# A change to a kernel

A Trainium2 kernel in raw Bass. Each change is traced through the code before it is run; then its result is given, and at the end why.

## The inputs

From the reference program:

~~~python
D_MODEL = 1024
BATCH = 1
SEQ = 1024
DEPTH = 2
GRID_W = 64
CTX_LEN = 256
HEAD_DIM = 64
GROUP_HEADS = 4
GROUP_WIDTH = GROUP_HEADS * HEAD_DIM
N_MIXERS = 4
MIX_WIDTH = N_MIXERS * GROUP_WIDTH
KV_HEADS = 2
KV_GROUPS = GROUP_HEADS // KV_HEADS
KV_WIDTH = KV_HEADS * HEAD_DIM
GDN_CONV = 3
GDN_CHUNK = 64
HGRN_CHUNK = 16
Q_BLOCK = 128
WINDOW = 128
ROPE_THETA = 10000.0
D_FF = 2816
FFN_CONV = 3
N_MOD = 6
EPS = 1e-6
NEG = -1e30
F32 = jnp.float32
IN_SIZES = (
    3 * GROUP_WIDTH,
    GROUP_WIDTH,
    2 * GROUP_HEADS,
    2 * GROUP_HEADS,
    GROUP_WIDTH,
    2 * KV_WIDTH,
    GROUP_WIDTH,
    2 * KV_WIDTH,
    GROUP_WIDTH,
    2 * GROUP_WIDTH,
    GROUP_WIDTH,
    GROUP_WIDTH,
)
IN_WIDTH = sum(IN_SIZES)
kernel_name = 'hybrid_parallel_heads_dit_block'
_drawn_inputs = setup_inputs
def setup_inputs(seed: int = 0) -> dict:
    key = jax.random.key(seed)
    ks = jax.random.split(key, 25)
    def normal(k, shape, scale):
        return jax.random.normal(k, shape, F32) * scale
    def gain(k, shape):
        return 1.0 + 0.05 * jax.random.normal(k, shape, F32)
    dt = jnp.exp(jax.random.uniform(ks[14], (DEPTH, 2, GROUP_HEADS), F32, math.log(1e-3), math.log(1e-1)))
    return {
        'x': normal(ks[0], (BATCH, SEQ, D_MODEL), 1.0),
        'c': normal(ks[1], (BATCH, D_MODEL), 1.0),
        'ctx': normal(ks[2], (BATCH, CTX_LEN, D_MODEL), 1.0),
        'c_ctx': normal(ks[3], (D_MODEL,), 1.0),
        'ada_w': normal(ks[4], (DEPTH, D_MODEL, N_MOD * D_MODEL), D_MODEL ** -0.5),
        'ada_b': normal(ks[5], (DEPTH, N_MOD * D_MODEL), 0.02),
        'norm_pre_mix': gain(ks[6], (DEPTH, D_MODEL)),
        'norm_post_mix': gain(ks[7], (DEPTH, D_MODEL)),
        'norm_pre_ffn': gain(ks[8], (DEPTH, D_MODEL)),
        'norm_post_ffn': gain(ks[9], (DEPTH, D_MODEL)),
        'w_in': normal(ks[10], (DEPTH, D_MODEL, IN_WIDTH), D_MODEL ** -0.5),
        'w_out': normal(ks[11], (DEPTH, MIX_WIDTH, D_MODEL), MIX_WIDTH ** -0.5),
        'gdn_conv_w': normal(ks[12], (DEPTH, GDN_CONV, 3 * GROUP_WIDTH), GDN_CONV ** -0.5),
        'gdn_a_log': jnp.log(jax.random.uniform(ks[13], (DEPTH, 2, GROUP_HEADS), F32, 1.0, 16.0)),
        'gdn_dt_bias': dt + jnp.log(-jnp.expm1(-dt)),
        'gdn_norm': gain(ks[15], (DEPTH, HEAD_DIM)),
        'attn_q_norm': gain(ks[16], (DEPTH, HEAD_DIM)),
        'attn_k_norm': gain(ks[17], (DEPTH, HEAD_DIM)),
        'swa_sink': normal(ks[18], (DEPTH, GROUP_HEADS), 0.5),
        'hgrn_lb_raw': normal(ks[19], (DEPTH, 2, GROUP_WIDTH), 0.5),
        'hgrn_norm': gain(ks[20], (DEPTH, HEAD_DIM)),
        'ffn_w_up': normal(ks[21], (DEPTH, D_MODEL, 2 * D_FF), D_MODEL ** -0.5),
        'ffn_conv_w': normal(ks[22], (DEPTH, FFN_CONV, 2 * D_FF), FFN_CONV ** -0.5),
        'ffn_conv_b': normal(ks[23], (DEPTH, 2 * D_FF), 0.02),
        'ffn_w_down': normal(ks[24], (DEPTH, D_FF, D_MODEL), D_FF ** -0.5),
    }
def setup_inputs(seed=0):
    import zlib
    import numpy as np
    out = dict(_drawn_inputs(seed))
    spreads = {}
    factors = {'gdn_norm': 2.953,
     'attn_q_norm': 8.0,
     'attn_k_norm': 8.0,
     'swa_sink': 59.076,
     'hgrn_lb_raw': 7.213,
     'hgrn_norm': 2.904,
     'ffn_conv_b': 4.096}
    for name, (base, spread) in spreads.items():
        noise = np.random.default_rng([zlib.crc32(name.encode()), seed]).standard_normal(out[name].shape)
        drawn = base * np.exp(spread * noise) if base else spread * noise
        out[name] = jnp.asarray(drawn.astype(out[name].dtype))
    for name, factor in factors.items():
        out[name] = (out[name] * factor).astype(out[name].dtype)
    return out
~~~

## The kernel

This version passes the check below. Parts that the changes do not touch are left out, as marked.

~~~python
from contextlib import ExitStack
import numpy as np
import concourse.bass as bass
from concourse import mybir
ALU = mybir.AluOpType
ACT = mybir.ActivationFunctionType
F32 = mybir.dt.float32
F32R = mybir.dt.float32r
U32 = mybir.dt.uint32
BF16 = mybir.dt.bfloat16
AX_X = mybir.AxisListType.X
P = 128
D_MODEL = 1024
SEQ = 1024
CTX = 256
T = SEQ + CTX
DEPTH = 2
HD = 64
H = 4
KD = D_MODEL // P
NT = T // P
# ... lines 22 to 33 left out
N_IN = 27
# ... lines 35 to 49 left out
V_SINK = V_LB + DEPTH * 4
# ... lines 51 to 103 left out
class Chip:
    def __init__(self, nc):
        self.nc = nc
        self.count = 0
# ... lines 108 to 113 left out
    def sb(self, stack, name, shape, dt=F32, side=None):
        return stack.enter_context(self.nc.sbuf_tensor(f"{name}_{self.count}", shape, dt, side=side))
    def twin(self, stack, name, shape):
        whole = self.sb(stack, name, shape)
        offset = self.nc.sbuf_base - 4 * int(np.prod(shape[1:]))
        return whole, self.nc.alloc_sbuf_tensor_at(f"{name}_rest_{self.count}", shape, F32R, offset=offset)
    def banks(self, stack, name, n):
        return stack.enter_context(self.nc.psum_tensor(f"{name}_{self.count}", [P, n * 512], F32))
    def sem(self, stack, name):
        return stack.enter_context(self.nc.semaphore(f"{name}_{self.count}"))
    def sems(self, stack, name, n):
        return [self.sem(stack, f"{name}{i}") for i in range(n)]
    def mark(self, name):
        if name not in self.lent:
            if len(self.lent) == len(self.marks):
                self.marks.append(Mark(self.sem(self.whole, f"mark{len(self.marks)}")))
            self.lent[name] = self.marks[len(self.lent)]
        return self.lent[name]
# ... lines 132 to 143 left out
        self.sem, self.base = sem, 0
    def at(self, n):
        return self.base + n
def load_phase(k, a):
    with k.phase() as st:
        own_a, vecs_dve, diff_act, own_v = (k.sem(st, s) for s in ("own_a", "vecs_dve", "diff_act", "own_v"))
        vecs_in, x_in = k.sem(st, "vecs_in"), k.sem(st, "x_in")
        with k.nc.Block() as block:
# ... lines 152 to 162 left out
            def _(act):
# ... lines 164 to 166 left out
                for l in range(DEPTH):
                    act.activation(k.all_sink[:, l], k.all_vecs[:, l, V_SINK:V_SINK + H], ACT.Copy,
                                   scale=-float(HD ** 0.5))
# ... lines 170 to 220 left out
    act.activation(out, sums, ACT.Ln, scale=1.0 / width, bias=k.eps[:, 0:1]).then_inc(own, 1)
    act.wait_ge(own, 1)
    act.sem_inc(own, -1)
    act.activation(out, out, ACT.Exp, scale=-0.5).then_inc(own, 1)
    act.wait_ge(own, 1)
    act.sem_inc(own, -1)
class Norm:
    def __init__(self, k, st, n, m_shift, m_scale, sq, acc, r, ps, spill=None, ada=None):
# ... lines 229 to 236 left out
        self.cond_done, self.ada_done, self.rows_done, self.turned = (
            k.mark(s) for s in ("ada_cond", "ada_done", "ada_rows", "ada_turned"))
# ... lines 239 to 291 left out
    def rest(self, eng, t, ready):
        k, n = self.k, self.n
        eng.tensor_tensor(k.lo[:, t, 0:n], k.h[:, t, 0:n], k.hi[:, t, 0:n].bitcast(F32), ALU.subtract)\
            .then_inc(ready, 1)
    def vector(self, dve, between):
# ... lines 297 to 333 left out
        def scale(t):
            dve.tensor_tensor(k.h[:, t, 0:n], k.xT[:, t, 0:n], self.ps[:, 0:n], ALU.mult).then_inc(self.scaled, 1)
        def rest(t):
            dve.wait_ge(self.hi_dve, 1)
            dve.sem_inc(self.hi_dve, -1)
            self.rest(dve, t, self.odd_pe)
# ... lines 340 to 394 left out
def input_projection_phase(k, a, layer):
    with k.phase() as st:
# ... lines 397 to 399 left out
        out = k.sb(st, "rows", [P, 2, T])
# ... lines 401 to 417 left out
        if layer == 0:
            early = k.h[:, :, :].rearrange("p t n -> p (t n)").rearrange("p (i c) -> p i c", c=2 * D_MODEL)
            late = ada_w[:, :, :, :].rearrange("p s n c -> p s (n c)")
            extra = k.banks(st, "ada_sums", 2)
# ... lines 422 to 659 left out
        for m, count in ((sq_done, 2), (sum_done, 2 * segments), (ln_done, 3), (root_done, 3), (gain_done, 0 if z_loaded else 2), (gated_done, 2),
                         (closed, 2)):
# ... lines 662 to 740 left out
def gdn_mixer_phase(k, qkv, bg_rows, out, with_ctx):
    with k.phase() as st:
# ... lines 743 to 753 left out
        last = [bg_rows[:, 2 * P * d:2 * P * (d + 1)].rearrange("q (r a f) -> q r a f", r=2, a=2) for d in range(2)]
# ... lines 755 to 763 left out
        after = k.sb(st, "after", [P, 2, NT, H])
# ... lines 765 to 840 left out
        with k.nc.Block() as block:
            @block.tensor
            def _(pe):
# ... lines 844 to 1069 left out
                def outputs_from_chunk(b, s, d):
# ... lines 1071 to 1079 left out
                    for a in both:
                        for p in both:
                            at = 2 * P * d + P * a + HD * r
                            mm = pe.matmul(O[half[p], at:at + HD], vn[d][half[r], p, a, :],
                                           attn[d][b % 3][half[r], 2 * a + p, :], start=False, stop=True,
                                           skip_group_check=True)
# ... lines 1086 to 1146 left out
            def _(act):
# ... lines 1148 to 1209 left out
                def key_solve(i):
# ... lines 1211 to 1215 left out
                    act.activation(wtn[:, :, :, :].rearrange("q d a t -> q (d a t)"), DT[:, :], ACT.Copy,
                                   scale=-1.0).then_inc(w_copied.sem, 1)
# ... lines 1218 to 1497 left out
def hgrn_mixer_phase(k, o, with_ctx):
    with k.phase() as st:
# ... lines 1500 to 1514 left out
        turned = [k.banks(st, f"turn{s}", 1) for s in range(2)]
        both = range(2)
        half = [slice(0, HD), slice(HD, P)]
        blocks = NT if with_ctx else SEQ // P
# ... lines 1519 to 1555 left out
        index = {e: m for m, e in enumerate(events)}
# ... lines 1557 to 1599 left out
        with k.nc.Block() as block:
# ... lines 1601 to 1615 left out
            def _(act):
                def gates(a, d):
# ... lines 1618 to 1620 left out
                    act.activation(kk[:, a, d, :], raw[:, d, :], ACT.Sigmoid, scale=-1.0).then_inc(sig_done.sem, 1)
# ... lines 1622 to 1676 left out
            def _(dve):
                def rows(a):
                    for d in both:
                        u = 2 * d + a
                        one_less = k.lb[:, 4 + u:5 + u]
                        dve.wait_ge(sig_done.sem, sig_done.at(2 * a + d + 1))
                        dve.tensor_scalar(kk[:, a, d, :], kk[:, a, d, :], one_less, None, ALU.mult)
                        dve.tensor_scalar(f[:, u, :], f[:, u, :], one_less, k.lb[:, u:u + 1], ALU.mult, ALU.add)\
                            .then_inc(rows_done.sem, 1)
# ... lines 1686 to 1799 left out
            def _(pool):
                def scale(a, l, g):
# ... lines 1802 to 1826 left out
            def _(pe):
# ... lines 1828 to 1880 left out
                def within_chunks(a, g):
# ... lines 1882 to 1885 left out
                    for c in range(c0, c0 + w):
                        for r in both:
                            for p in both:
                                at = 512 * r + HD * (c - c0)
                                mm = pe.matmul(place[half[p], at:at + HD], vt[half[r], a, c, half[p]],
                                               attn[half[r], a, p, c, :], start=(c == c0), stop=False,
                                               skip_group_check=True)
# ... lines 1893 to 1952 left out
        for m, count in ((sig_done, 4), (rows_done, 4), (clear_done, 1), (masks_done, 1), (zero_done, 1),
                         (diag_in, 4), (started, 2), (queries_scaled, 24), (diag_done, 2 * len(widths)), (diag_read, 2 * len(widths)),
                         (step_done, 24), (lv_done, 24), (dve_merged, 20), (act_merged, 4), (turn_done, 18),
                         (turn_taken, 18), (add_done, 8), (tots_done, 12), (chunk_part, 4), (gathered, 24), (out_done, 4), (out_added, 4), (wide_done, 2)):
# ... lines 1957 to 1964 left out
class DeltaQueriesAhead:
# ... lines 1966 to 1969 left out
    def load(self, eng):
        k = self.k
        for j in range(2):
            eng.dma_start(k.oT[:, j, :], k.rows[T_GDN[j]]).then_inc(k.delta_ahead[j].sem, 16)
        eng.dma_start(self.raw, k.rows[T_BETA][0:HD]).then_inc(k.gates_ahead.sem, 16)
    def rope(self, dve, n, i):
# ... lines 1976 to 1979 left out
        elif (n, i) == (2, 4):
            dve.wait_ge(k.minus_ahead.sem, k.minus_ahead.at(1))
            dve.tensor_tensor(soft, soft, lin, ALU.subtract).then_inc(k.less_ahead.sem, 1)
# ... lines 1983 to 1993 left out
    def gates(self, act, n, i):
        k = self.k
        if (n, i) == (1, 3):
            act.wait_ge(k.gates_ahead.sem, k.gates_ahead.at(16))
            act.activation(self.lin[self.used], self.raw[self.used], ACT.Copy, scale=-1.0).then_inc(k.lin_ahead.sem, 1)
# ... lines 1999 to 2002 left out
        elif (n, i) == (3, 3):
            act.wait_ge(k.less_ahead.sem, k.less_ahead.at(1))
            act.activation(self.soft[self.used], self.soft[self.used], ACT.Exp).then_inc(k.exp_ahead.sem, 1)
# ... lines 2006 to 2008 left out
        elif (n, i) == (6, 3):
            act.wait_ge(k.sum_ahead.sem, k.sum_ahead.at(1))
            act.activation(self.raw[0:2 * H], self.lin[0:2 * H], ACT.Exp, scale=-1.0).then_inc(k.beta_ahead.sem, 1)
    def close(self):
        k = self.k
        k.gates_ahead.base += 16
        k.lin_ahead.base += 2
# ... lines 2016 to 2022 stand in the diff
        self.k, self.tiles, self.x, self.swapped, self.v = k, tiles, x, swapped, v
    def load(self, eng, tail=None):
        k = self.k
        for j in range(3):
            rows = k.rows[self.tiles[j]]
            if tail is not None and j == 2:
                tail.copies(eng)
# ... lines 2030 to 2036 stand in the diff
    def rope(self, dve, n, i):
        k, j = self.k, n - 2
        if not 0 <= j < 3:
# ... lines 2040 to 2049 left out
        elif i == 8:
            dve.wait_ge(k.sin_ahead.sem, k.sin_ahead.at(j + 1))
            dve.wait_ge(k.cos_ahead.sem, k.cos_ahead.at(j + 1))
            dve.tensor_tensor(x, x, swapped, ALU.add).then_inc(k.roped_ahead.sem, 1)
# ... lines 2054 to 2062 left out
def attention_rows_phase(k, rows, normed, extra, QA, QB, KA, KB, VO):
    with k.phase() as st:
# ... lines 2065 to 2078 left out
        ready = roped if normed else k.roped_ahead
        hi_pool = k.mark("hi_pool")
        def wait_rounded(eng, e, g):
            if e:
                eng.wait_ge(hi_pool.sem, hi_pool.at(1 + g))
            else:
                eng.wait_ge(hi_done.sem, hi_done.at(3 + 2 * e + g))
        with k.nc.Block() as block:
            @block.sync
            def _(sp):
                if normed:
                    rows.load_values(sp)
                for g in range(2):
                    sp.wait_ge(hi_done.sem, hi_done.at(1 + g))
                    sp.dma_start(KB[own_rows[g], g, :].bitcast(F32), KA[own_rows[g], g, :].bitcast(F32)).then_inc(dup_in.sem, 16)
                for e in range(1 if normed else 2):
                    for g in range(2):
                        wait_rounded(sp, e, g)
                        sp.dma_start(QA[far_rows[g], 2 * g + e, :].bitcast(F32),
                                     QA[own_rows[g], 2 * g + e, :].bitcast(F32)).then_inc(dup_in.sem, 16)
                sp.wait_ge(dup_in.sem, dup_in.at(4 * 16 if normed else 6 * 16))
            @block.scalar
            def _(act):
# ... lines 2102 to 2106 left out
                def factor(j):
# ... lines 2108 to 2111 left out
                    act.activation(r[j], r[j], ACT.Exp, scale=-0.5).then_inc(root_done.sem, 1)
                def values():
                    act.wait_ge(vt_done.sem, vt_done.at(1))
                    for g in range(2):
                        act.activation(VO[:, g, :, 0:HD],
                                       ps[1][:, 0:T].rearrange("p (c f) -> p c f", f=P)[:, :, HD * g:HD * (g + 1)],
                                       ACT.Copy).then_inc(vo_done.sem, 1)
                def context(j):
                    act.wait_ge(sq_done.sem, sq_done.at(j + 1))
                    act.activation(x[j][:, SEQ:T], x[j][:, SEQ:T], ACT.Copy, scale=k.vec(gains[j])).then_inc(context_done.sem, 1)
# ... lines 2122 to 2132 left out
                for g in range(2):
                    act.activation(KA[own_rows[g], g, :], x[0][own_rows[g], :], ACT.Copy).then_inc(hi_done.sem, 1)
                act.wait_ge(ready.sem, ready.at(2))
                for g in range(2):
                    act.activation(QA[own_rows[g], 2 * g, :], x[1][own_rows[g], :], ACT.Copy).then_inc(hi_done.sem, 1)
                values()
            @block.vector
            def _(dve):
# ... lines 2141 to 2158 left out
                def rest_of_keys():
                    for g in range(2):
                        dve.wait_ge(hi_done.sem, hi_done.at(g + 1))
                        dve.tensor_tensor(KA[far_rows[g], g, :], x[0][own_rows[g], :],
                                          KA[own_rows[g], g, :].bitcast(F32), ALU.subtract).then_inc(lo_dve.sem, 1)
                def rest_of_queries(e):
                    for g in range(2):
                        wait_rounded(dve, e, g)
                        dve.tensor_tensor(QB[own_rows[g], 2 * g + e, :], x[1 + e][own_rows[g], :],
                                          QA[own_rows[g], 2 * g + e, :].bitcast(F32), ALU.subtract).then_inc(lo_dve.sem, 1)
# ... lines 2169 to 2191 left out
            def _(pool):
                def zero_queries(g):
                    return pool.memset(QB[far_rows[g], 2 * g:2 * g + 2, :].bitcast(F32), 0.0)
                if normed:
                    pool.memset(VO[:, :, :, HD:P], 1.0).then_inc(zero_done.sem, 1)
                    for g in range(2):
# ... lines 2198 to 2201 left out
                        pool.memset(KB[far_rows[g], g, :].bitcast(F32), 0.0).then_inc(zero_done.sem, 1)
                        pool.wait_ge(zero_done.sem, zero_done.at(4 * g + 3))
                        pool.memset(KB[one:one + 1, g, :].bitcast(F32), 1.0).then_inc(zero_done.sem, 1)
                        pool.wait_ge(zero_done.sem, zero_done.at(4 * g + 4))
                        pool.memset(KB[one + 32:one + 33, g, :].bitcast(F32), 1.0).then_inc(zero_done.sem, 1)
                    pool.wait_ge(zero_done.sem, zero_done.at(9))
                else:
                    pool.wait_ge(k.roped_ahead.sem, k.roped_ahead.at(3))
                    for g in range(2):
                        pool.tensor_copy(QA[own_rows[g], 2 * g + 1, :], x[2][own_rows[g], :]).then_inc(hi_pool.sem, 1)
                    for g in range(2):
                        zero_queries(g).then_inc(zero_done.sem, 1)
                        pool.wait_ge(zero_done.sem, zero_done.at(g + 1))
            @block.tensor
# ... lines 2216 to 2233 left out
        rows.close()
        if normed:
            for m in (sq_done, sums_done, ln_done, root_done, context_done, roped, sin_done, cos_done, added):
                m.base += 3
        else:
            rows.close_rope()
            hi_pool.base += 2
        for m, n in ((vt_done, 1), (vo_done, 2), (hi_done, 4), (lo_dve, 4 if normed else 6),
                     (dup_in, 64 if normed else 96), (zero_done, 9 if normed else 2)):
            m.base += n
class LastQueries:
    def __init__(self, k, x, QA, QB):
        self.k, self.x, self.QA, self.QB = k, x, QA, QB
        self.own = [slice(HD * g, HD * (g + 1)) for g in range(2)]
        self.far = [slice(HD * (1 - g), HD * (2 - g)) for g in range(2)]
    def rounded(self, act, n, i):
        if n or i > 1:
            return
        act.activation(self.QA[self.own[i], 2 * i + 1, :], self.x[self.own[i], :], ACT.Copy).then_inc(self.k.tail_hi.sem, 1)
    def rests(self, dve, n, i):
# ... lines 2254 to 2257 left out
        dve.tensor_tensor(self.QB[self.own[g], 2 * g + 1, :], self.x[self.own[g], :],
                          self.QA[self.own[g], 2 * g + 1, :].bitcast(F32), ALU.subtract).then_inc(k.tail_lo.sem, 1)
    def copies(self, eng):
        k = self.k
        for g in range(2):
            eng.wait_ge(k.tail_hi.sem, k.tail_hi.at(g + 1))
            eng.dma_start(self.QA[self.far[g], 2 * g + 1, :].bitcast(F32), self.QA[self.own[g], 2 * g + 1, :].bitcast(F32))\
                .then_inc(k.tail_dup.sem, 16)
        eng.wait_ge(k.tail_lo.sem, k.tail_lo.at(2))
# ... lines 2267 to 2275 left out
        self.g, self.heads, self.first, self.width = g, heads, first, width
        self.units, self.maxima = units, maxima
def query_blocks(window, with_ctx):
    near_ctx = SEQ // P
    blocks = []
    for b in range(2):
        for h in (0, 2, 1, 3):
            q0 = 512 * b
            if not window:
                units = [[(j, h, q0, 512, 0, 0, ())] for j in (8, 9, 0, 1, 2, 3, 4, 5, 6, 7)]
                maxima = [(h, q0 + P * i, [(lo, n, lo) for lo, n in SEGS], (), 0, T) for i in range(4)]
            else:
                units = [[(near_ctx + j, h, q0, 512, 0, 0, ())] for j in range(2)]
                def piece(key, at):
# ... lines 2290 to 2297 left out
                for c in range(4 * b, 4 * b + 4):
                    lo, hi = max(c - 1, 0), min(c + 1, 7)
                    w = P * (hi + 1 - lo)
                    near, at_ctx, first, end = (1024, 768, 768, 1024 + w) if c % 2 and len(blocks) > 1 else (512 - w, 512, 512 - w, 768)
                    bands = (((near, 1),) if c > 0 else ()) + (((near + P * (c + 1 - lo), 2),) if c < 7 else ())
                    maxima.append((h, P * c, [(P * lo, w, near), (SEQ, CTX, at_ctx)], bands, first, end))
            blocks.append(Queries(h // 2, [h], q0, 512, units, maxima))
    if with_ctx:
        for g in range(2):
            units = [[(near_ctx + j, 2 * g + x, SEQ, CTX, CTX * x, CTX * x, ()) for x in range(2)] for j in range(2)]
            maxima = [(2 * g + x, SEQ + P * i, [(SEQ, CTX, 512 + 512 * i)], (), 512 + 512 * i, 768 + 512 * i)
# ... lines 2309 to 2321 stand in the diff
        outs = [spare[:, 512 * s:512 * s + 512] for s in range(2)]
        mrow = spare[:, 1024:1536]
# ... lines 2324 to 2329 stand in the diff
        count = len(blocks)
        first_unit = [sum(len(b.units) for b in blocks[:n]) for n in range(count + 1)]
        scale = HD ** -0.5
        far = [HD * (1 - g) for g in range(2)]
        def scores_of(n, p):
            return spare if p % 2 and n < (2 if window else 1) else scores
        def maxima_after(n, i):
            last = len(blocks[n].units) - 1
# ... lines 2338 to 2355 stand in the diff
                if tail is not None:
# ... lines 2357 to 2363 stand in the diff
                    h, q, keys, bands, lo, hi = blocks[n].maxima[p]
                    g = blocks[n].g
                    if tail is not None and (n, p) == (2, 0):
                        tail.wait(pe)
                    place = scores_of(n, p)
                    taken, shared = 4 * n + p, window and n > 1
                    if shared or n < (2 if window else 1):
# ... lines 2371 to 2384 left out
                def max_rows(n):
                    g = blocks[n].g
                    pe.wait_ge(neg_done.sem, neg_done.at(n + 1))
                    if n:
                        pe.wait_ge(mlo_done.sem, mlo_done.at(n))
                    if n and window:
                        pe.wait_ge(sink_done.sem, sink_done.at(n))
                    for p in range(4):
                        mm = pe.matmul(mrow[far[g]:far[g] + HD, p * P:(p + 1) * P],
                                       negm[:, n % 3, p:p + 1].to_broadcast([P, HD]), k.const(C_IDENT),
                                       start=True, stop=True)
                    mm.then_inc(mrow_done.sem, 1)
                def products(n, i):
                    g, u = blocks[n].g, first_unit[n] + i
# ... lines 2399 to 2404 stand in the diff
                        pe.matmul(turned[u % 2][:, at:at + w], KA[:, g, cols], QA[:, h, q:q + w],
                                  start=True, stop=False)
                        mm = pe.matmul(turned[u % 2][:, at:at + w], KB[:, g, cols], QB[:, h, q:q + w],
                                       start=False, stop=True)
                        for b_at, which in bands:
                            mm = pe.matmul(turned[u % 2][:, b_at:b_at + P], masks[:, 0, :], masks[:, which, :],
                                           start=False, stop=True, skip_group_check=True)
                    mm.then_inc(s2_done.sem, 1)
                def values(n, i):
                    g, u = blocks[n].g, first_unit[n] + i
                    if i == 0 and n >= 2:
# ... lines 2416 to 2426 stand in the diff
                    maximum(0, p)
                if window:
                    for p in range(2):
                        maximum(1, p)
# ... lines 2431 to 2449 stand in the diff
                    u = first_unit[n] + i
                    w = sum(piece[3] for piece in blocks[n].units[i])
# ... lines 2452 to 2457 stand in the diff
                    b = blocks[n]
                    o = far[b.g]
                    act.wait_ge(mrow_done.sem, mrow_done.at(n + 1))
                    place = QB[o:o + HD, b.heads[0]:b.heads[0] + len(b.heads), b.first:b.first + b.width]
                    act.activation(place, mrow[o:o + HD, 0:512].rearrange("p (a f) -> p a f", f=b.width), ACT.Copy)\
                        .then_inc(mhi_done.sem, 1)
                    if window:
                        if n >= 3:
                            act.wait_ge(den_done.sem, den_done.at(n - 2))
                        for e, h in enumerate(b.heads):
                            at = slice(e * b.width, (e + 1) * b.width)
                            ins = act.activation(sinks[HD:P, n % 3, at], mrow[o:o + HD, at], ACT.Exp,
                                                 scale=scale, bias=k.vecs[o:o + HD, V_SINK + h:V_SINK + h + 1])
                        ins.then_inc(sink_done.sem, 1)
                def inverse(n):
# ... lines 2473 to 2475 left out
                    else:
                        act.wait_ge(pv_done.sem, pv_done.at(first_unit[n + 1]))
                        if n >= 2:
                            act.wait_ge(out_done.sem, out_done.at(n - 1))
                        sums = outs[n % 2][HD:P, 0:512]
# ... lines 2481 to 2502 stand in the diff
                        if tail is not None:
                            tail.rounded(act, n, i)
                inverse(count - 1)
            @block.vector
            def _(dve):
                def maximum(n, p):
                    lo, hi = blocks[n].maxima[p][4:6]
# ... lines 2510 to 2524 left out
                def rows(n):
                    b = blocks[n]
                    o = far[b.g]
                    place = QB[o + 32:o + HD, b.heads[0]:b.heads[0] + len(b.heads), b.first:b.first + b.width]
                    dve.wait_ge(mhi_done.sem, mhi_done.at(n + 1))
                    if window:
                        dve.wait_ge(sink_done.sem, sink_done.at(n + 1))
                    dve.tensor_tensor(place, mrow[o + 32:o + HD, 0:512].rearrange("p (a f) -> p a f", f=b.width),
                                      place.bitcast(F32), ALU.subtract).then_inc(mlo_done.sem, 1)
                def denominator(n):
                    if window:
                        dve.wait_ge(pv_done.sem, pv_done.at(first_unit[n + 1]))
# ... lines 2537 to 2539 left out
                def output(n):
                    b = blocks[n]
                    dve.wait_ge(share_done.sem, share_done.at(n + 1))
                    for e, h in enumerate(b.heads):
                        at = slice(e * b.width, (e + 1) * b.width)
                        ins = dve.tensor_tensor(
# ... lines 2546 to 2551 stand in the diff
                    for p in range(2):
                        maximum(1, p)
# ... lines 2554 to 2565 stand in the diff
                            output(n - 1)
                        ahead.rope(dve, n, i)
                        if tail is not None:
                            tail.rests(dve, n, i)
                denominator(count - 1)
                output(count - 1)
                dve.wait_ge(out_done.sem, out_done.at(count))
        for m in (mrow_done, mhi_done, mlo_done, neg_done, log_done, share_done, out_done):
            m.base += count
        for m in (s1_done, max_done):
            m.base += 4 * count
        for m in (s2_done, prob_done, pv_done):
            m.base += first_unit[count]
# ... lines 2579 to 2584 stand in the diff
def load_attention_ahead(k, a, sp):
    sp.dma_start(k.table[:, :], a["consts"][:, N_MIX:NC]).then_inc(k.table_ahead.sem, 16)
    full_rows(k, None).load(sp)
def attention_groups(k, a, with_ctx):
# ... lines 2589 to 2604 stand in the diff
        k.delta = DeltaQueriesAhead(k)
        attention_phase(k, QA, QB, KA, KB, VO, 4, True, with_ctx, k.delta)
        k.table_ahead.base += 16
class Refresh:
# ... lines 2609 to 2617 left out
    def mark(self, name):
        return self.k.mark(name)
# ... lines 2620 to 2662 left out
    def exp1(self, act, s):
# ... lines 2664 to 2666 left out
        act.activation(self.r1[:, 0:w], self.r1[:, 0:w], ACT.Exp, scale=-0.5).then_inc(r1_done.sem, 1)
# ... lines 2668 to 2720 left out
    def exp2(self, act, s):
        ln2_done, r2_done = self.mark("ln2_done"), self.mark("r2_done")
        act.wait_ge(ln2_done.sem, ln2_done.at(s + 1))
        act.activation(self.factor2_of(s), self.factor2_of(s), ACT.Exp, scale=-0.5).then_inc(r2_done.sem, 1)
# ... lines 2725 to 2735 left out
    def lower(self, dve, s, t):
        hi_done, lo_done = self.mark("hi_done"), self.mark("lo_done")
        dve.wait_ge(hi_done.sem, hi_done.at(8 * s + t + 1))
        dve.scalar_tensor_tensor(self.k.lo[:, t, self.cols(s)], self.k.h[:, t, self.cols(s)],
                                 self.mod(self.m_shift, s, t), self.k.hi[:, t, self.cols(s)].bitcast(F32),
                                 ALU.add, ALU.subtract).then_inc(lo_done.sem, 1)
# ... lines 2742 to 2755 left out
def mix_out_ffn_phase(k, a, layer, n):
    with k.phase() as st:
        f = k.xT
        segs = ([(SEQ, n - SEQ)] if n > SEQ else []) + [(0, 512), (512, 512)]
        last = len(segs) - 1
# ... lines 2761 to 2777 left out
        def over(name, shape, offset, dt=F32):
# ... lines 2779 to 2859 left out
        def sync_group(sp, j, first=False, last=False):
# ... lines 2861 to 2917 left out
        def round_up(act, s):
            act.wait_ge(wu_in[s], 16)
            act.sem_inc(wu_in[s], -16)
            act.activation(wu_hi[:, s], wu_raw[:, s], ACT.Copy).then_inc(own["act"], 1)
# ... lines 2922 to 2924 left out
        def round_down(act, hi=wd_hi, raw=wd_raw):
            for u in range(FG):
                act.wait_ge(wd_in[u], 16)
                act.sem_inc(wd_in[u], -16)
                act.activation(hi[:, u], raw[:, u], ACT.Copy).then_inc(own["act"], 1)
# ... lines 2930 to 2932 left out
        def centre(act, j, u, s):
# ... lines 2934 to 2938 left out
            act.activation(k.taps[:, s, 0:4], k.vecs[:, bass.ds(V_FCONV + s * KF + j * FG + u, 4, 2 * KF)],
                           ACT.Copy).then_inc(own["act"], 1)
# ... lines 2941 to 2947 left out
        def scalar_group(act, j, parity, first=False, last=False):
            for u in range(FG):
# ... lines 2950 to 2966 left out
                act.activation(g_hi[:, parity, u, 0:n], g_whole[:, parity, u, 0:n], ACT.Copy).then_inc(own["act"], 1)
# ... lines 2968 to 2988 left out
        def vector_down(dve, first=False, last_group=False):
# ... lines 2990 to 3073 left out
        def pool_group(pool, parity, first=False, last=False):
# ... lines 3075 to 3098 left out
        with k.nc.Block() as block:
# ... lines 3100 to 3127 left out
            def _(pe):
                for i, (s, p, t) in enumerate(instances):
# ... lines 3130 to 3132 left out
                    def halves(u):
# ... lines 3134 to 3366 left out
        for m, count in ((x_closed, KD - len(by_pool)), (x_closed_pool, len(by_pool)), (fmod_done, KD), (f_done, KD), (fsq_done, KD), (facc_done, KD - 3), (fsum_done, 1), (fln_done, 1),
                         (froot_done, 1), (fscaled, KD)):
# ... lines 3369 to 3372 left out
        for m, count in ((w_hi_done, len(loads)), (w_lo_done, len(loads)), (o_hi_done, end), (o_lo_done, end),
                         (out_done, end), (evicted, end), (spilled, 16 * (last + 1))):
            m.base += count
def build(nc, a):
    k = Chip(nc)
    with ExitStack() as st:
        k.whole = st
        k.rows = nc.dram_tensor("rows", (N_IN, P, T), F32).ap()
# ... lines 3381 to 3393 left out
        k.sin_ahead, k.cos_ahead, k.roped_ahead = (Mark(k.sem(st, m)) for m in "sin_ahead cos_ahead roped_ahead".split())
# ... lines 3395 to 3406 left out
        for layer in range(DEPTH):
            with_ctx = layer < DEPTH - 1
# ... lines 3409 to 3431 left out
def layouts(x, c, ctx, c_ctx, ada_w, ada_b, norm_pre_mix, norm_post_mix, norm_pre_ffn, norm_post_ffn,
# ... lines 3433 to 3451 left out
    for l in range(DEPTH):
        w = w_in[l]
        qkv_z, beta, a, rest = w[:, :1024], w[:, 1024:1032], w[:, 1032:1040], w[:, 1040:].copy()
        for at in (0, 512):
            q = rest[:, at:at + 256].reshape(-1, H, HD)[:, heads]
            rest[:, at:at + 256] = q.reshape(-1, 256)
        last = np.zeros((D_MODEL, P), w.dtype)
# ... lines 3459 to 3496 left out
~~~

## The check

Each version is built for the chip and then run in the instruction-level simulator with its race detector on. The run must end, and the outputs must be finite and agree with the reference within bounds. A version can fail by a data race, a semaphore race, a deadlock, NaN or inf, wrong values, a read of memory that it has not written, or a refusal by the build. The simulator fills memory that was never written with NaN and refuses most reads of bytes that still belong to an earlier tile.

## Change 1, to the kernel above

~~~diff
--- before.py
+++ after.py
@@ -2016,7 +2016,7 @@
         for m in (k.minus_ahead, k.less_ahead, k.plus_ahead, k.exp_ahead, k.log_ahead, k.sum_ahead, k.decay_ahead,
                   k.beta_ahead):
             m.base += 1
-    def load_values(self, eng):
+    def load_values(self, eng, behind_rope=False):
         pass
 class RowsAhead:
     def __init__(self, k, tiles, x, swapped, v):
@@ -2030,7 +2030,9 @@
             eng.dma_start(self.x[j], rows).then_inc(k.x_ahead[j].sem, 16)
             for e in range(2):
                 eng.dma_start(self.swapped[j][e:P:2, 0:SEQ], rows[1 - e:P:2, 0:SEQ]).then_inc(k.swapped_ahead[j].sem, 16)
-    def load_values(self, eng):
+    def load_values(self, eng, behind_rope=False):
+        if behind_rope:
+            eng.wait_ge(self.k.roped_ahead.sem, self.k.roped_ahead.at(1))
         eng.dma_start(self.v, self.k.rows[self.tiles[3]]).then_inc(self.k.v_ahead.sem, 16)
     def gates(self, act, n, i):
         pass
@@ -2309,13 +2311,18 @@
                       for x in range(2) for i in range(2)]
             blocks.append(Queries(g, [2 * g, 2 * g + 1], SEQ, CTX, units, maxima))
     return blocks
-def attention_phase(k, QA, QB, KA, KB, VO, oT_tile, window, with_ctx, ahead=None, tail=None):
+def attention_phase(k, QA, QB, KA, KB, VO, oT_tile, window, with_ctx, ahead=None, tail=None, halves=None):
     with k.phase() as st:
         masks = k.sb(st, "masks", [P, 3, P], F32R)
-        prob = k.sb(st, "prob", [P, 3, 512])
+        prob, prob_lo = k.twin(st, "prob", [P, 3, 512])
         negm = k.sb(st, "negm", [P, 3, 4])
         share = k.sb(st, "share", [HD, 2, 512])
-        sinks = k.sb(st, "sinks", [P, 3, 512])
+        if window:
+            sinks = k.sb(st, "sinks", [P, 3, 512])
+        else:
+            prob_hi = k.sb(st, "prob_hi", [P, 3, 512], F32R)
+            VO_hi, value_rests = halves
+        ahead_by = 1 if window else 2
         scores = k.banks(st, "scores", 3)
         turned = [k.banks(st, f"turned{s}", 1) for s in range(2)]
         spare = k.banks(st, "outs", 3)
@@ -2324,6 +2331,8 @@
         names = ("masks_in s1_done max_done neg_done mrow_done mhi_done mlo_done sink_done s2_done prob_done "
                  "pv_done den_done share_done out_done").split()
         log_done = k.mark("log_done")
+        prob_hi_done, prob_lo_done, value_hi_done, value_lo_done, value_rounded = (
+            k.mark(m) for m in "prob_hi_done prob_lo_done value_hi_done value_lo_done value_rounded".split())
         masks_in, s1_done, max_done, neg_done, mrow_done, mhi_done, mlo_done, sink_done, s2_done, prob_done, \
             pv_done, den_done, share_done, out_done = (k.mark(n) for n in names)
         blocks = query_blocks(window, with_ctx)
@@ -2338,18 +2347,21 @@
             if window:
                 here = [(n + 2, p) for p in range(4) if min(p, last) == i] if n + 2 < count else []
             elif n + 1 < 8:
-                here = [(n + 1, i // 2)] if i % 2 == 0 and (2 if n == 0 else 0) <= i < 8 else []
+                here = [(n + 1, (0, 2, 4, 5).index(i))] if i in (0, 2, 4, 5) and (n or i) else []
             elif n == 7 and with_ctx:
                 here = [(8, i)] if i < 4 else [(9, i - 5)] if 5 <= i < 9 else []
             else:
                 here = []
             return here
         def rows_after(n, i):
-            if n + 1 >= count:
-                return False
             if window:
-                return i == min(1, len(blocks[n].units) - 2)
-            return i == (7 if n < 7 else 4 if n == 7 else 0)
+                return [n + 1] if n + 1 < count and i == min(1, len(blocks[n].units) - 2) else []
+            if n < 7:
+                return [n + 1] if i == 6 else []
+            return [{4: 8, 9: 9}[i]] if with_ctx and n == 7 and i in (4, 9) else []
+        def unit_after(n, i):
+            u = first_unit[n] + i + ahead_by
+            return next(((m, u - first_unit[m]) for m in range(count) if first_unit[m] <= u < first_unit[m + 1]), None)
         with k.nc.Block() as block:
             @block.sync
             def _(sp):
@@ -2357,7 +2369,7 @@
                     ahead.load(sp, tail)
                 else:
                     ahead.load(sp)
-                ahead.load_values(sp)
+                ahead.load_values(sp, not window)
             @block.tensor
             def _(pe):
                 def maximum(n, p):
@@ -2399,6 +2411,8 @@
                     if i == 0:
                         pe.wait_ge(mlo_done.sem, mlo_done.at(n + 1))
                     if u >= 2:
+                        if not window:
+                            pe.wait_ge(prob_hi_done.sem, prob_hi_done.at(u - 1))
                         pe.wait_ge(prob_done.sem, prob_done.at(u - 1))
                     for key, h, q, w, at, out, bands in blocks[n].units[i]:
                         cols = slice(key * P, (key + 1) * P)
@@ -2416,11 +2430,26 @@
                         pe.wait_ge(out_done.sem, out_done.at(n - 1))
                     if window and u == 0:
                         pe.wait_ge(max_done.sem, max_done.at(8))
-                    pe.wait_ge(prob_done.sem, prob_done.at(u + 1))
+                    if window:
+                        pe.wait_ge(prob_done.sem, prob_done.at(u + 1))
+                    else:
+                        pe.wait_ge(prob_hi_done.sem, prob_hi_done.at(u + 1))
+                        pe.wait_ge(prob_lo_done.sem, prob_lo_done.at(u + 1))
+                        if u == 0:
+                            pe.wait_ge(value_rounded.sem, value_rounded.at(2))
+                            pe.wait_ge(value_lo_done.sem, value_lo_done.at(2))
                     for e, (key, h, q, w, at, out, bands) in enumerate(blocks[n].units[i]):
-                        mm = pe.matmul(outs[n % 2][:, out:out + w], VO[:, g, key, :], prob[:, u % 3, at:at + w],
-                                       start=(i == 0 and e == 0), stop=(i == len(blocks[n].units) - 1),
-                                       skip_group_check=True)
+                        first, last = i == 0 and e == 0, i == len(blocks[n].units) - 1
+                        if window:
+                            mm = pe.matmul(outs[n % 2][:, out:out + w], VO[:, g, key, :], prob[:, u % 3, at:at + w],
+                                           start=first, stop=last, skip_group_check=True)
+                        else:
+                            pe.matmul(outs[n % 2][:, out:out + w], VO_hi[:, g, key, :], prob_hi[:, u % 3, at:at + w],
+                                      start=first, stop=False, skip_group_check=True)
+                            pe.matmul(outs[n % 2][0:HD, out:out + w], value_rests[:, g, key, :], prob_hi[:, u % 3, at:at + w],
+                                      start=False, stop=False, skip_group_check=True)
+                            mm = pe.matmul(outs[n % 2][:, out:out + w], VO_hi[:, g, key, :], prob_lo[:, u % 3, at:at + w],
+                                           start=False, stop=last, skip_group_check=True)
                     mm.then_inc(pv_done.sem, 1)
                 pe.wait_ge(masks_in.sem, masks_in.at(1))
                 for p in range(4):
@@ -2431,19 +2460,17 @@
                 max_rows(0)
                 for p in range(2, 4) if window else range(1):
                     maximum(1, p)
-                products(0, 0)
+                for i in range(ahead_by):
+                    products(0, i)
                 for n in range(count):
-                    last = len(blocks[n].units) - 1
-                    for i in range(last + 1):
-                        if i < last:
-                            products(n, i + 1)
-                        elif n + 1 < count:
-                            products(n + 1, 0)
+                    for i in range(len(blocks[n].units)):
+                        if unit_after(n, i):
+                            products(*unit_after(n, i))
                         values(n, i)
                         for m, p in maxima_after(n, i):
                             maximum(m, p)
-                        if rows_after(n, i):
-                            max_rows(n + 1)
+                        for m in rows_after(n, i):
+                            max_rows(m)
             @block.scalar
             def _(act):
                 def exponential(n, i):
@@ -2452,6 +2479,9 @@
                     act.wait_ge(s2_done.sem, s2_done.at(u + 1))
                     if u >= 3:
                         act.wait_ge(pv_done.sem, pv_done.at(u - 2))
+                    if not window:
+                        act.activation(prob_hi[:, u % 3, 0:w], turned[u % 2][:, 0:w], ACT.Exp, scale=scale)\
+                            .then_inc(prob_hi_done.sem, 1)
                     act.activation(prob[:, u % 3, 0:w], turned[u % 2][:, 0:w], ACT.Exp, scale=scale)\
                         .then_inc(prob_done.sem, 1)
                 def rows(n):
@@ -2481,22 +2511,27 @@
                     act.activation(share[:, n % 2, :], sums, ACT.Ln).then_inc(log_done.sem, 1)
                     act.wait_ge(log_done.sem, log_done.at(n + 1))
                     act.activation(share[:, n % 2, :], share[:, n % 2, :], ACT.Exp, scale=-1.0).then_inc(share_done.sem, 1)
+                if not window:
+                    for g in range(2):
+                        act.activation(value_rests[:, g, :, :], VO[:, g, :, 0:HD], ACT.Copy)\
+                            .then_inc(value_hi_done.sem, 1)
+                    for g in range(2):
+                        act.wait_ge(value_lo_done.sem, value_lo_done.at(g + 1))
+                        act.activation(VO_hi[:, g, :, :], VO[:, g, :, :], ACT.Copy).then_inc(value_rounded.sem, 1)
                 act.activation(masks[:, 0, :], k.const(C_IDENT), ACT.Copy)
                 act.activation(masks[:, 1:3, :],
                                k.table[:, 0:3 * P].rearrange("p (m f) -> p m f", f=P)[:, 0:3:2, :], ACT.Copy)\
                     .then_inc(masks_in.sem, 1)
                 act.preload_act_table_set("natural_log_exp_and_others")
                 rows(0)
-                exponential(0, 0)
+                for i in range(ahead_by):
+                    exponential(0, i)
                 for n in range(count):
-                    last = len(blocks[n].units) - 1
-                    for i in range(last + 1):
-                        if i < last:
-                            exponential(n, i + 1)
-                        elif n + 1 < count:
-                            exponential(n + 1, 0)
-                        if rows_after(n, i):
-                            rows(n + 1)
+                    for i in range(len(blocks[n].units)):
+                        if unit_after(n, i):
+                            exponential(*unit_after(n, i))
+                        for m in rows_after(n, i):
+                            rows(m)
                         if n and i == 0:
                             inverse(n - 1)
                         ahead.gates(act, n, i)
@@ -2546,6 +2581,18 @@
                             k.oT[HD * (h % 2):HD * (h % 2 + 1), oT_tile + b.g, b.first:b.first + b.width],
                             outs[n % 2][0:HD, at], share[:, n % 2, at], ALU.mult)
                     ins.then_inc(out_done.sem, 1)
+                def rest(n, i):
+                    u = first_unit[n] + i
+                    w = sum(piece[3] for piece in blocks[n].units[i])
+                    dve.wait_ge(prob_hi_done.sem, prob_hi_done.at(u + 1))
+                    dve.wait_ge(prob_done.sem, prob_done.at(u + 1))
+                    dve.tensor_tensor(prob_lo[:, u % 3, 0:w], prob[:, u % 3, 0:w], prob_hi[:, u % 3, 0:w].bitcast(F32),
+                                      ALU.subtract).then_inc(prob_lo_done.sem, 1)
+                if not window:
+                    for g in range(2):
+                        dve.wait_ge(value_hi_done.sem, value_hi_done.at(g + 1))
+                        dve.tensor_tensor(value_rests[:, g, :, :], VO[:, g, :, 0:HD],
+                                          value_rests[:, g, :, :].bitcast(F32), ALU.subtract).then_inc(value_lo_done.sem, 1)
                 for p in range(4):
                     maximum(0, p)
                 if window:
@@ -2554,12 +2601,17 @@
                 rows(0)
                 for p in range(2, 4) if window else range(1):
                     maximum(1, p)
+                if not window:
+                    rest(0, 0)
                 for n in range(count):
                     for i in range(len(blocks[n].units)):
+                        u = first_unit[n] + i + 1
+                        if not window and u < first_unit[count]:
+                            rest(*((n, i + 1) if u < first_unit[n + 1] else (n + 1, 0)))
                         for m, p in maxima_after(n, i):
                             maximum(m, p)
-                        if rows_after(n, i):
-                            rows(n + 1)
+                        for m in rows_after(n, i):
+                            rows(m)
                         if n and i == 0:
                             denominator(n - 1)
                         if n and i == 1:
@@ -2579,6 +2631,11 @@
         if window:
             for m in (sink_done, den_done):
                 m.base += count
+        else:
+            for m in (prob_hi_done, prob_lo_done):
+                m.base += first_unit[count]
+            for m in (value_hi_done, value_lo_done, value_rounded):
+                m.base += 2
         masks_in.base += 1
 def full_rows(k, v):
     return RowsAhead(k, (T_BK, T_BQ, T_BQ + 1, T_BV), [k.oT[:, t, :] for t in (0, 1, 4)], [k.oT[:, t, :] for t in (2, 3, 5)], v)
@@ -2589,16 +2646,18 @@
     with k.phase() as st:
         QA, QB = (k.sb(st, n, [P, H, T], F32R) for n in ("QA", "QB"))
         KA, KB = (k.sb(st, n, [P, 2, T], F32R) for n in ("KA", "KB"))
-        VO = k.sb(st, "VO", [P, 2, NT, P])
+        VO, VO_hi = k.twin(st, "VO", [P, 2, NT, P])
         assert k.nc.sbuf_base == k.table_at
         k.sb(st, "trig_place", [P, NC - N_MIX])
         extra = k.sb(st, "extra", [P, 3, T])
         full = full_rows(k, extra[:, 0, :])
         window = RowsAhead(k, (T_CK, T_CQ, T_CQ + 1, T_CV), [k.oT[:, t, :] for t in (0, 1, 4)],
-                           [k.oT[:, 5, :], extra[:, 0, :], extra[:, 1, :]], extra[:, 2, :])
+                           [k.oT[:, 5, :], extra[:, 0, :], extra[:, 1, :]], k.oT[:, 5, :])
+        rests_at = k.nc.sbuf_base - 4 * T
+        value_rests = k.nc.alloc_sbuf_tensor_at(f"value_rests_{k.count}", [P, 2, NT, HD], F32R, offset=rests_at)
         attention_rows_phase(k, full, True, extra, QA, QB, KA, KB, VO)
         tail = LastQueries(k, full.x[2], QA, QB)
-        attention_phase(k, QA, QB, KA, KB, VO, 2, False, with_ctx, window, tail)
+        attention_phase(k, QA, QB, KA, KB, VO, 2, False, with_ctx, window, tail, (VO_hi, value_rests))
         tail.close()
         attention_rows_phase(k, window, False, extra, QA, QB, KA, KB, VO)
         k.decay_place = extra
~~~

### Trace

1. Hunks in order.
- `load_values` gains `behind_rope`; `RowsAhead` then waits `roped_ahead.at(1)` before the values DMA.
- `prob` gets an F32R twin `prob_lo` on the same bytes; `prob_hi` takes the place of `sinks` in the full pass.
- Five new marks.
- `maxima_after` and `rows_after` are re-timed; `unit_after` looks `ahead_by` units ahead (2 in the full pass).
- PE `products` waits `prob_hi_done`; `values` issues three matmuls into `outs[n % 2]`.
- ACT: a second Exp into `prob_hi`; copies into `value_rests` and `VO_hi`.
- DVE: `rest`, and the `value_rests` subtract.
- Mark bases.
- `VO_hi` is a twin of `VO`; the window values move to `k.oT[:, 5, :]`; `value_rests` lies over `extra[:, 2, :]`.

2. Space. `prob_hi` and `sinks` are both 6144 bytes. Twins add nothing. `value_rests` is 2·10·64·4 = 5120 bytes = 4·T, exactly `extra[:, 2, :]`. The window pass no longer loads values there.

3. Value split. ACT writes rounded `value_rests[g]` and increments `value_hi_done`. DVE waits `at(g + 1)`, writes VO − rounded in place and increments `value_lo_done`. ACT waits `value_lo_done.at(g + 1)` before rounding VO in place through `VO_hi`, so DVE's read of the unrounded values is over. PE waits `value_rounded.at(2)` and `value_lo_done.at(2)` at u = 0. The ones columns pass through the copy unchanged. Each name is written before PE reads it.

4. Window values in `oT[:, 5]`. That tile also holds `swapped[0]` of the window rows. `rope` has j = n − 2, so `roped_ahead` reaches 1 after the add at (2, 8), which reads `swapped`. SP's DMA waits for that value. No engine in this block waits on `v_ahead` in the printed lines, so no cycle forms. The window rows phase reads the values before the window pass writes its outputs to tiles 4 and 5. In that rows phase, whether ACT's plain `VO` writes and any use of `extra[:, 2]` follow the twin reads depends on the block boundary, as for other phase handovers; lines 2065 to 2078 are left out.

5. Full-pass schedule. Blocks 0–7 have 10 units; blocks 8 and 9 have 2. `first_unit` = 0, 10, …, 80, 82, 84 with context.
PE order: P0, P1, then per step P(u+2), V(u).
ACT order: E0, E1, then E(u+2).
DVE order: R0, then R(u+1).
P(u) waits `prob_hi_done` and `prob_done` at u−1, meaning E(u−2) has released bank `turned[u % 2]`. For P2 the count is 1, which is E0, and E0 read bank 0. Closed.
E(u) waits `pv_done.at(u - 2)`, meaning V(u−3) is done. For E3 the count is 1, which is V0, the reader of slot 0 of `prob_hi` and `prob_lo`. V0 itself waited `prob_lo_done.at(1)`, so R0's reads of slot 0 are over as well.
R(u) waits for both Exp results at u+1 and overwrites `prob` in place as `prob_lo`. V(u) waits `prob_lo_done.at(u + 1)`.

6. Cycle test on the steady step. E(u+2) needs P(u+2) and V(u−1), and both stand on PE before V(u). V(u) needs R(u), which needs E(u), issued two ACT steps earlier. No cycle.

7. Row maxima for n < 7. Maxima fall at i = 0, 2, 4, 5 → p = 0..3. For n = 0, i = 0 is skipped because `maximum(1, 0)` is in the prologue. `max_rows(n + 1)` runs at step 6, after `neg_done` from DVE's maximum at step 5. DVE step 5 starts with R(10n+6), which needs E(10n+6) from ACT step 4, so it is reachable. P(n+1, 0) is issued at step 8 and waits `mlo_done.at(n + 2)`, incremented by DVE `rows` at step 6. That follows R(10n+7), from ACT step 5, and ACT `rows` at step 6, after E(10n+8). All of these are reachable.

8. Block 7 with context. Maxima (8, 0..3) run at i = 0..3 and `rows(8)` at i = 4. Maxima (9, 0..3) run at i = 5..8 and `rows(9)` at i = 9.
PE step (7,8): P80 needs `mlo_done.at(9)`, given at step 4.
PE step (7,9): P81, V79, `max_rows(9)`.
PE step (8,0): P82 = (9,0) waits `mlo_done.at(10)`.
DVE step (7,9): R80 needs E80 from ACT (7,8). Then `rows(9)` waits `mhi_done.at(10)`.
ACT (7,9): E81 needs P81 and V78. Then `rows(9)` needs `max_rows(9)`, after V79, which needs R79 from DVE (7,8).
The chain resolves. `mrow` reuse is guarded by `mlo_done.at(n)`. `negm` slots for blocks 8, 9 are 2, 0. Row calls total 1+7+2 = 10 = `count`; without context, 8.

9. Normalisation. ACT step (n,0): E(first+2), then `inverse(n - 1)` waits `pv_done.at(first_unit[n])`, which is V of the last unit, earlier on PE.
V(n,0) waits `out_done.at(n - 1)`, from DVE step (n−1,1), which follows R(n−1,2).
For n = 9, V82 needs output(7), at DVE (8,1), after R82. R82 needs E82 at ACT (8,0), which needs P82 and V79. ACT then runs `inverse(7)`, which gives `share_done` for output(7). No cycle.
V80 needs output(6), long done. Steps (9,0) and (9,1) have `unit_after` None.

10. PSUM flags. `start=first` is set only on the first matmul of the block, covering all 128 partitions. The Trainium skill, page "PSUM — Partial Sum Buffer", states that this clears the written-bits of the whole bank on the quadrants written, and that later matmuls overwrite where a bit is clear and add where it is set. In blocks 8 and 9, piece e = 1 at columns 256–511 overwrites with its first matmul, and the 64-row rest matmul and the `prob_lo` matmul then add. The sum is hi·hi + lo·hi + hi·lo, and rows 64–127 receive prob_hi + prob_lo. The dropped lo·lo term is small.

11. Operand legality. The second matmul is F32R with 64 output partitions from partition 0. The same page mentions float32r forcing the column group without forbidding this shape. The new matmuls' operands are written under F32R names by ACT or DVE. PSUM banks: the two Exps reading one bank are both on ACT. DVE `rest` touches only SBUF, with both inputs starting at partition 0.

12. ACT neighbours. The two Exps write different tiles and share only a read. The two `value_rests` copies touch disjoint g. `VO_hi[g]` is rewritten after a wait that covers ACT's earlier read of `VO[g]` by way of DVE.

13. Tail hooks. `tail.wait` at maximum (2,0) stays at step (1,0). `rounded` runs at ACT (0,0) and (0,1), as before. SP's `tail.copies` come before the new wait.

14. Bases. `prob_hi_done` and `prob_lo_done` each get `first_unit[count]` increments: for `prob_lo_done`, R0 plus one per step with u < total. The value marks get 2 each. In the window pass `ahead_by` = 1 reproduces the old order. How `mark` lends semaphores between phases is partly left out.

15. Weighing. No printed line leaves an access unordered, a wait unmet or an unwritten read. The riskiest new access is the values DMA into `oT[:, 5]`, closed by `eng.wait_ge(self.k.roped_ahead.sem, self.k.roped_ahead.at(1))`. Next is the in-place `prob_lo` write, closed by DVE's waits for both Exp results at u+1 and, for the reuse of the slot, by ACT's `pv_done.at(u - 2)` wait. The remaining risk is a build refusal of the 64-partition F32R matmul. The forecast is a pass.

Verdict before the run: it passes the check (chance of passing: 66 in 100).

### Result

The version read memory that it had not written, or went out of bounds.

~~~text
RuntimeError: Attempt to read data for sbuf tensor VO_7 (id: 73) accessed memory that's potentially conflicting with
  - VO_rest_7_3631 (line 119, 
~~~

## Trying a fix

The simulator refuses a read through `VO_7` of bytes held by its twin `VO_rest_7_3631`, which is `VO_hi`; the message is cut after "line 119". `VO, VO_hi = k.twin(...)` is the line that set this off. In the full pass ACT copies all 128 columns of `VO[:, g, :, :]` into `VO_hi[:, g, :, :]`, so the ones columns HD:P also pass to the second name. The window rows phase rewrites only `VO[:, g, :, 0:HD]`; `pool.memset(VO[:, :, :, HD:P], 1.0)` stands under `if normed`. The window pass's `values` then reads all of `VO[:, g, key, :]`. A repair can write HD:P under `VO` again before that. PE needs these columns under `VO_hi` in the full pass, so the cure belongs in the other branch of the rows phase, with its count.

~~~diff
--- before.py
+++ after.py
@@ -2215,4 +2215,6 @@
                         zero_queries(g).then_inc(zero_done.sem, 1)
                         pool.wait_ge(zero_done.sem, zero_done.at(g + 1))
+                    pool.memset(VO[:, :, :, HD:P], 1.0).then_inc(zero_done.sem, 1)
+                    pool.wait_ge(zero_done.sem, zero_done.at(3))
             @block.tensor
             def _(pe):
@@ -2242,5 +2244,5 @@
             hi_pool.base += 2
         for m, n in ((vt_done, 1), (vo_done, 2), (hi_done, 4), (lo_dve, 4 if normed else 6),
-                     (dup_in, 64 if normed else 96), (zero_done, 9 if normed else 2)):
+                     (dup_in, 64 if normed else 96), (zero_done, 9 if normed else 3)):
             m.base += n
 class LastQueries:
~~~

Every column that the window pass reads through `VO` is now written under that name: 0:HD by ACT, HD:P by Pool, on disjoint bytes. The third `zero_done` increment follows Pool's wait for the first two, and the base grows by 3 to match. No space is added. The risks are a left-out line that depends on the old count, and a second ownership or ordering fault in `extra[:, 2, :]` or `k.oT[:, 5, :]` that the refused read hid. A pass is more likely than not. Chance of passing: 77 in 100.

The patched version passed the check.

The run confirms that the new memset and its count lift the refusal; it was not run on a chip. The rounding copy leaves 1.0 in columns HD:P, so the memset writes the value already there: it quiets the check rather than changing a result. The cost is one more Pool memset and wait in the window rows phase. The split products stay whole, and neither hunk was tested alone.

## Why change 1 failed

The rule comes from the check: most reads of bytes that still belong to another tile are refused, this one among them, whatever value they hold. In the kernel before the change `VO` had no twin, so the ones written once under that name served both passes.

The bytes likely still held 1.0 after the rounding copy, so the repair changes ownership rather than values. Only the checker appears to object (not run on a chip).

The trace in hindsight. Step 3 closed with "The ones columns pass through the copy unchanged. Each name is written before PE reads it." It checked values and the new names in the full pass only. It did not ask which name owns the ones columns afterwards, and its last sentence does not carry over to the window pass.

Step 4 came close. It spoke of "ACT's plain `VO` writes" in the window rows phase, but treated the matter as ordering across a block boundary and did not check whether those writes cover what the window pass reads. The slice `0:HD` in `values()`, set against the whole `VO[:, g, key, :]` in the window matmul, showed the gap.

Step 14's remark that `ahead_by` = 1 reproduces the old order is about order alone, and says nothing of the renamed bytes that the window pass inherits. Step 15's claim that no printed line leaves "an unwritten read" fails under the check's rule of ownership, and so does its view that the remaining risk was a build refusal of the 64-partition F32R matmul. The space figures and semaphore counts in steps 2 and 5–9 hold on a recount; the patched version needs one more count, the third `zero_done`.

To carry over. When a change writes a buffer through an aliased twin name, list every later read under the original name, in later phases too. Check that each column those reads cover is rewritten under that name first, constants set once included, or that the read goes through the name that wrote the column last.
